# A change to a kernel

A Trainium2 kernel in raw Bass. Each change is traced through the code before it is run; then its result is given, and at the end why.

## The inputs

From the reference program:

~~~python
D_MODEL = 1024
BATCH = 1
SEQ = 256
DEPTH = 2
HEAD_DIM = 64
RET_DIM = D_MODEL // 4
RET_HEADS = RET_DIM // HEAD_DIM
RET_CHUNK = 128
SSD_DIM = D_MODEL // 2
SSD_HEADS = SSD_DIM // HEAD_DIM
SSD_GROUPS = 2
SSD_STATE = 64
SSD_CONV = 4
SSD_CHUNK = 128
SSD_CONV_DIM = SSD_DIM + 2 * SSD_GROUPS * SSD_STATE
SWA_DIM = D_MODEL // 4
SWA_HEADS = SWA_DIM // HEAD_DIM
SWA_KV_HEADS = 2
SWA_KV_DIM = SWA_KV_HEADS * HEAD_DIM
WINDOW = 128
REL_BUCKETS = 32
REL_MAX_DIST = WINDOW
MIX_DIM = RET_DIM + SSD_DIM + SWA_DIM
IN_SIZES = (RET_DIM, RET_DIM, RET_DIM, RET_DIM,
            SSD_DIM, SSD_CONV_DIM, SSD_HEADS,
            SWA_DIM, SWA_KV_DIM, SWA_KV_DIM)
IN_DIM = sum(IN_SIZES)
D_FF = 2816
N_EXPERTS = 8
TOP_K = 2
D_FF_EXPERT = 3584
N_DENSE = (DEPTH + 1) // 2
N_MOE = DEPTH // 2
DEEPNORM_ALPHA = (2 * DEPTH) ** 0.25
DEEPNORM_BETA = (8 * DEPTH) ** -0.25
LN_EPS = 1e-5
CHUNK = 64
N_MEM = 256
MLSTM_HEADS = 4
MLSTM_WIDTH = D_MODEL
QKV_BLOCK = 4
MLSTM_CONV = 4
def setup_inputs(seed=0):
    out = dict(first_inputs(seed))
    for name, value in second_inputs(seed + 1).items():
        if name != "x":
            out[name + "_2"] = value
    return out
def setup_inputs(seed=0):
    import zlib
    import numpy as np
    out = dict(_drawn_inputs(seed))
    spreads = {}
    factors = {'conv_b': 3.517,
     'ssd_norm_w': 2.783,
     'sinks': 7.304,
     'router_b': 4.965,
     'ml_conv_b_2': 3.308,
     'ml_norm_g_2': 6.043,
     'ml_skip_2': 8.0,
     'cv_ln_g_2': 4.883,
     'cv_ln_b_2': 5.718,
     'cv_b_pw_2': 3.518,
     'norm_x_2': 8.0,
     'norm_mem_2': 8.0,
     'norm_ffn_2': 2.706,
     'ffn_b_up_2': 2.691,
     'ffn_dw_b_2': 2.776,
     'final_norm_2': 2.786}
    for name, (base, spread) in spreads.items():
        noise = np.random.default_rng([zlib.crc32(name.encode()), seed]).standard_normal(out[name].shape)
        drawn = base * np.exp(spread * noise) if base else spread * noise
        out[name] = __import__('jax').numpy.asarray(drawn.astype(out[name].dtype))
    for name, factor in factors.items():
        out[name] = (out[name] * factor).astype(out[name].dtype)
    return out
~~~

## The kernel

This version passes the check below. Parts that the changes do not touch are left out, as marked.

~~~python
import math
import numpy as np
import concourse.bass as bass
from concourse import mybir
from contextlib import ExitStack
F32 = mybir.dt.float32
F32R = mybir.dt.float32r
I32 = mybir.dt.int32
ACT = mybir.ActivationFunctionType
ALU = mybir.AluOpType
AX = mybir.AxisListType.X
AP = bass.AP
# ... lines 13 to 21 left out
NRAW = 4
# ... lines 23 to 59 left out
    for nm, r, key in (("b_ada", 48, "b_ada"), ("conv_b", 6, "conv_b"), ("ssd_norm", 4, "ssd_norm_w")):
# ... lines 61 to 65 left out
    for nm, r, key in (("norm_mix", 8, "norm_mix_2"), ("b_in", 48, "b_in_2"), ("ml_conv_b", 8, "ml_conv_b_2"),
                       ("ml_norm_g", 8, "ml_norm_g_2"), ("ml_skip", 8, "ml_skip_2"), ("cv_dw_b", 8, "cv_dw_b_2"),
                       ("cv_ln_g", 8, "cv_ln_g_2"), ("cv_ln_b", 8, "cv_ln_b_2"), ("cv_b_pw", 8, "cv_b_pw_2"),
                       ("norm_x", 8, "norm_x_2"), ("norm_mem", 8, "norm_mem_2"), ("norm_ffn", 8, "norm_ffn_2"),
                       ("ffn_b_up", 44, "ffn_b_up_2"), ("ffn_dw_b", 44, "ffn_dw_b_2")):
        rows.append((two(nm), r, A[key].rearrange("l (r q) -> (l r) q", q=128)))
    for nm, r, key in (("ml_conv_w", 32, "ml_conv_w_2"), ("cv_dw_w", 248, "cv_dw_w_2"), ("ffn_dw_w", 132, "ffn_dw_w_2")):
        rows.append((two(nm), r, A[key].rearrange("l k (r q) -> (l k r) q", q=128)))
    return rows
def u_fm(w, n0, n1, key):
    return [(key, w[:, n:min(n + 256, n1)].rearrange("(c p) n -> p c n", p=128)) for n in range(n0, n1, 256)]
def u_tm(w, k0, k1, key):
    return [(key, w[128 * k:128 * (k + 2), :].rearrange("(c p) n -> p c n", p=128)) for k in range(k0, k1, 2)]
def u_blk(w, n0, n1, key, kc=4):
# ... lines 80 to 94 left out
def u_moe(wg, wu, wd):
    out = []
    for n in range(7 * NEXP + 1):
        x, b = n // 7, n % 7
        if x < NEXP:
            out += u_blk(wg[x], 512 * b, 512 * b + 512, f"moe{x}g") + u_blk(wu[x], 512 * b, 512 * b + 512, f"moe{x}u")
        if n > 0:
# ... lines 102 to 108 stand in the diff
        out += u_fm(w, 2304, 2312, f"in{l}dt") + u_fm(w, 1536, 2304, f"in{l}x") + u_fm(w, 2312, 2568, f"in{l}q")
        out += u_fm(w, 2568, 2696, f"in{l}k") + u_fm(w, 2696, 2824, f"in{l}v")
        for j in range(3):
            out += u_blk(w, 512 * j, 512 * j + 512, f"in{l}r{j}")
        out += u_tm(A["w_out"][l], 0, 8, f"out{l}")
# ... lines 114 to 136 stand in the diff
    def __init__(self, sem, unit=1):
        self.sem, self.unit, self.n, self.total, self.at = sem, unit, 0, 0, {}
    def up(self, *step):
        self.n += self.unit
        self.total = max(self.total, self.n)
        if step:
            assert self.at.setdefault(step, self.n) == self.n, step
        return self.sem, self.unit
# ... lines 145 to 148 left out
    def all(self):
        return self.sem, max(self.total, 1)
# ... lines 151 to 161 left out
def emit_program(nc, ctx, A, out):
    signals = []
    def sig(name, unit=1):
        signals.append(Signal(ctx.enter_context(nc.semaphore(name)), unit))
        return signals[-1]
# ... lines 167 to 181 left out
    PS = ctx.enter_context(nc.psum_tensor("PS", [128, 8, 512], F32))
# ... lines 183 to 188 left out
    def ar(off, *shape):
        n = int(np.prod(shape))
        assert off + n <= ARENA, (off, shape)
        a = AR[:, off:off + n]
        if len(shape) == 2:
            a = a.rearrange("p (a b) -> p a b", a=shape[0])
        if len(shape) == 3:
            a = a.rearrange("p (a b c) -> p a b c", a=shape[0], b=shape[1])
        return a
# ... lines 198 to 215 left out
    SMT = sm(256)
    HSC, HSH = sm(8), sm(8)
    FLAG = sm(1).bitcast(I32)
# ... lines 219 to 226 stand in the diff
    hi, lo, used = sig("hi"), sig("lo"), sig("used")
    pe_fm, act_fm, dve_fm, act_ev, pe_tm = sig("pe_fm"), sig("act_fm"), sig("dve_fm"), sig("act_ev"), sig("pe_tm")
    pe_front, act_front, dve_front = sig("pe_front"), sig("act_front"), sig("dve_front")
    pe_ada, dve_ada = sig("pe_ada"), sig("dve_ada")
    pe_mix, act_mix, dve_mix, pool_mix = sig("pe_mix"), sig("act_mix"), sig("dve_mix"), sig("pool_mix")
    pe_res, act_res, dve_res = sig("pe_res"), sig("act_res"), sig("dve_res")
    act_ffn, dve_ffn = sig("act_ffn"), sig("dve_ffn")
    pe_moe, act_moe, dve_moe = sig("pe_moe"), sig("act_moe"), sig("dve_moe")
    pe_two, act_two, dve_two, pool_two = sig("pe_two"), sig("act_two"), sig("dve_two"), sig("pool_two")
# ... lines 236 to 264 left out
    def pcol(name, i=0):
        o = pc_at[name] + i
        return PC[:, o:o + 1]
    def pcols(name, n, i=0):
        o = pc_at[name] + i
# ... lines 270 to 280 stand in the diff
    ring, slot_of, before, held = [0, 1], [], [], {}
    EARLY = {CH["in0dt"][0]: NRAW + 3, CH["in0x"][2]: NRAW + 4, CH["in0q"][0]: NRAW + 5}
    EARLY_AT = {NRAW + 3: 1536, NRAW + 4: 13602, NRAW + 5: 6144}
# ... lines 284 to 291 stand in the diff
            slot_of.append(EARLY[i])
        else:
            slot_of.append(ring[0])
# ... lines 295 to 301 stand in the diff
        if slot_of[i] < NRAW:
            return RAW[:, slot_of[i], 0:size(i)]
        o = EARLY_AT[slot_of[i]] if i in EARLY else 2048 * (slot_of[i] - NRAW)
        return AR[:, o:o + size(i)]
    def hi_of(i):
        return HI[:, nth[i] % NH, 0:size(i)].rearrange("p (c n) -> p c n", c=plan[i][1].shape[1])
    def lo_of(i):
        return LO[:, nth[i] % NH, 0:size(i)].rearrange("p (c n) -> p c n", c=plan[i][1].shape[1])
# ... lines 310 to 322 stand in the diff
            *raw[slot_of[i]].up(i))
    def split_hi(a):
        n = cursor["hi"]
        cursor["hi"] += 1
        if n < len(halved):
            i = halved[n]
            a.wait_ge(*raw[slot_of[i]](i))
            if n >= NH:
                a.wait_ge(*used(halved[n - NH]))
            a.activation(HI[:, n % NH, 0:size(i)], raw_at(i), ACT.Copy).then_inc(*hi.up(i))
    def split_lo(v):
        m = cursor["lo"]
        cursor["lo"] += 1
        if m < len(halved):
            i = halved[m]
            n = size(i)
            v.wait_ge(*hi(i))
            v.tensor_tensor(LO[:, m % NH, 0:n], raw_at(i), HI[:, m % NH, 0:n].bitcast(F32), ALU.subtract).then_inc(
                *lo.up(i))
# ... lines 342 to 371 left out
    def pe_gemm_fm(t, key, H, L, banks, ready):
        for j, i in enumerate(CH[key]):
            b, nbs = banks[j % len(banks)], max(1, plan[i][1].shape[2] // 128)
            t.wait_ge(*lo(i))
            if j >= len(banks):
                t.wait_ge(*act_ev(key, j - len(banks)))
# ... lines 378 to 386 left out
            z.then_inc(*used.up(i))
    def pe_gemm_tm(t, key, H, L, banks, ready, between=None):
        for j, i in enumerate(CH[key]):
            if between:
                between(j)
            t.wait_ge(*lo(i))
            t.wait_ge(*ready(j))
            mm_down(t, i, lambda c: H[:, 2 * j + c, :], lambda c: L[:, 2 * j + c, :], banks, j == 0, j == 3,
                    key).then_inc(*used.up(i))
# ... lines 396 to 411 left out
    def pe_to_fm(t, tag, src, banks, half=None, order=(0, 1, 2, 3), ready=None):
        for n, cp in enumerate(order):
            b = banks[cp % len(banks)]
            if n >= len(banks):
                t.wait_ge(*dve_fm(tag, "lo", order[n - len(banks)]))
            if half and cp % 2 == 0:
                t.wait_ge(*half(cp // 2))
            if ready:
                t.wait_ge(*ready(cp))
            turn(t, [(PS[:, b, 256 * ci + 128 * tt:256 * ci + 128 * tt + 128],
                      src[:, tt, 128 * (2 * cp + ci):128 * (2 * cp + ci) + 128])
                     for ci in range(2) for tt in range(2)]).then_inc(*pe_fm.up(tag, cp))
    def fm_bank(banks, cp, ci):
        return PS[:, banks[cp % len(banks)], 256 * ci:256 * ci + 256]
    def act_fm_scaled(a, tag, banks, H, scale, order=(0, 1, 2, 3)):
# ... lines 427 to 432 left out
    def dve_fm_scaled(v, tag, banks, H, L, scale, order=(0, 1, 2, 3)):
# ... lines 434 to 443 left out
    def act_fm_biased(a, tag, banks, func, scale, bias, cols=XF):
# ... lines 445 to 450 left out
    def dve_fm_biased(v, tag, H, L, cols=XF):
# ... lines 452 to 475 left out
        a.activation(tt, tt, ACT.Exp, scale=-1.0).then_inc(*sa.up(*step, "exp"))
# ... lines 477 to 506 left out
    ADA, ADA_OF = [], []
    for blocks, cols, slots, accs in (([(0, 0)], 2048, [ar(8192 + 2048 * i, 2048) for i in range(4)], [ar(2304, 2048)]),
                                      ([(0, 1), (0, 2)], 1024, [RAW[:, 2, 0:1024], RAW[:, 2, 1024:2048]], [RAW[:, 3, :]]),
                                      ([(1, 0), (1, 1), (1, 2)], 2048, [ar(8192, 2048), ar(10240, 2048)],
                                       [ar(12288, 2048), ar(14336, 2048)])):
# ... lines 512 to 521 left out
    def ada_load(s, m):
        l, b, k, c0, cols, sl, slot, acc, prev, _ = ADA[m]
# ... lines 524 to 529 left out
    def ada_step(v, m):
        l, b, k, c0, cols, sl, slot, acc, _, acc_user = ADA[m]
# ... lines 532 to 641 left out
        a.activation(COS, ang, ACT.Sin, scale=0.5).then_inc(*act_front.up("cos"))
# ... lines 643 to 748 left out
        for nb in range(2):
# ... lines 750 to 772 left out
    XD = ar(14626, 2, 512)
# ... lines 774 to 783 left out
    mx, ng, den, ek = [SMT[:, 128 + 8 * i:136 + 8 * i] for i in range(4)]
    def halves(a):
        return a.rearrange("p (t h) -> p t h", t=2)
    def pe_mixer1(t, l):
# ... lines 788 to 923 left out
        for k in range(2):
            for h in range(8):
                xv = lambda j: XD[:, j, 64 * h:64 * h + 64]
# ... lines 927 to 952 left out
    def act_mixer1(a, l):
# ... lines 954 to 1053 left out
        for k in range(2):
            a.wait_ge(*dve_mix("gated", l, k))
            for g in range(2):
                z = a.activation(SQR[:, k, 256 * g:256 * g + 256], XS[:, k, 256 * g:256 * g + 256], ACT.Square,
                                 scale=1.0 / 16, accum_out=m4[:, 2 * k + g:2 * k + g + 1])
# ... lines 1059 to 1071 left out
    def dve_mixer1(v, l):
# ... lines 1073 to 1250 left out
        for k in range(2):
            v.wait_ge(*pe_mix("y", l, k))
            v.tensor_tensor(XS[:, k, :], PS[:, 4 + k, :], XS[:, k, :], ALU.add).then_inc(*dve_mix.up())
            v.wait_ge(*act_ev(f"in{l}r2", k))
# ... lines 1255 to 1269 left out
        if l == 1:
            v.wait_ge(*pe_res("rows", "scale", 1))
# ... lines 1272 to 1289 left out
    def pe_ffn(t, key, tag, free_g, free_u, done, before_end):
        n = 0
        for p in range(N_PAIRS + 1):
            if p < N_PAIRS:
                for half, nm in ((0, "g"), (1, "u")):
                    i, b = CH[key + nm][p], (p % 2) * 2 + half
                    t.wait_ge(*lo(i))
                    if p > 1:
                        t.wait_ge(*(free_u(p - 2) if half else free_g(p - 2)))
                    if p + half == 0:
                        for q in range(4):
                            t.wait_ge(*dve_fm(tag, "lo", q))
# ... lines 1302 to 1304 left out
                    mm_fm(t, i, b, X1H, X1L, 1, range(8)).then_inc(*used.up(i))
                    done(n, p)
                    n += 1
            for q in downs(p):
                i = CH[key + "d"][q]
                t.wait_ge(*lo(i))
                t.wait_ge(*dve_ffn(key, "lo", q))
                if q == N_PAIRS - 1:
                    before_end()
                mm_down(t, i, lambda c: RH3[:, q % 3, c, :], lambda c: RL3[:, q % 3, c, :], [4, 5, 6, 7], q == 0,
                        q == N_PAIRS - 1, key + "d").then_inc(*used.up(i))
                done(n, p)
                n += 1
    def act_hidden(a, key, p, src):
        a.wait_ge(*dve_ffn(key, "hid", p))
        if p > 2:
            a.wait_ge(*used(CH[key + "d"][p - 3]))
        a.activation(RH3[:, p % 3].rearrange("p c n -> p (c n)"), src, ACT.Copy).then_inc(*act_ffn.up(key, "hi", p))
    def dve_hidden(v, key, p, src):
        v.wait_ge(*act_ffn(key, "hi", p))
        v.tensor_tensor(RL3[:, p % 3].rearrange("p c n -> p (c n)"), src,
                        RH3[:, p % 3].rearrange("p c n -> p (c n)").bitcast(F32), ALU.subtract).then_inc(
            *dve_ffn.up(key, "lo", p))
    def ada_of(n):
# ... lines 1329 to 1335 stand in the diff
            s.dma_start(MEM[:, k, :], A["mem_2"][0, 128 * k:128 * k + 128, :]).then_inc(*mem_in.up(k))
    def act_memory_squares(a):
        act_squares(a, MEM, lambda k, ns: MSQ[:, k, ns], lambda q: mem_in(1), "mem")
    def dve_memory(v):
        v.wait_ge(*pool_rs("rms", "mem"))
        dve_scale(v, MEM, MEM, RSM, "mem")
    def pe_memory(t):
        t.wait_ge(*dve_two("normed", 1, "mem"))
        t.wait_ge(*act_res("rows", (0, 1), 1))
        for cp in range(4):
            if cp > 1:
                t.wait_ge(*act_front("late", (1, 2)[cp - 2]))
            turn(t, [(PS[:, MEM_BANKS[cp], 256 * ci + 128 * tt:256 * ci + 128 * tt + 128],
                      MEM[:, tt, 128 * (2 * cp + ci):128 * (2 * cp + ci) + 128])
                     for ci in range(2) for tt in range(2)]).then_inc(*pe_fm.up("mem", cp))
    def act_memory(a):
        for cp in range(4):
            a.wait_ge(*pe_fm("mem", cp))
            a.activation(MT[:, 2 * cp:2 * cp + 2, :], PS[:, MEM_BANKS[cp], :].rearrange("p (c n) -> p c n", c=2),
# ... lines 1355 to 1369 stand in the diff
                t.wait_ge(*dve_ffn("ffn", "hid", p - 1))
# ... lines 1371 to 1376 left out
        pe_to_fm(t, ("f", 0), X, [2, 3], lambda nb: dve_res("z", 0, 0, nb))
        pe_ffn(t, "ffn", ("f", 0), lambda p: act_ffn("ffn", "silu", p) if p not in (2, 5) else dve_ada("mod", 3 + p // 3),
               lambda p: dve_ffn("ffn", "hid", p), done, before_end)
    def act_ffn1(a):
# ... lines 1381 to 1383 left out
        for p in range(N_PAIRS):
            split_hi(a)
            split_hi(a)
            a.wait_ge(*used(CH["ffng"][p]))
# ... lines 1388 to 1401 left out
    def dve_ffn1(v):
# ... lines 1403 to 1408 left out
        def hidden(p):
            v.wait_ge(*act_ffn("ffn", "silu", p))
            v.wait_ge(*used(CH["ffnu"][p]))
# ... lines 1412 to 1447 left out
    GL = X1L[:, :, :].rearrange("p a b -> p (a b)").rearrange("p (s c n) -> p s c n", s=2, c=8)
# ... lines 1449 to 1455 stand in the diff
            turn(t, [(PS[:, cp, 256 * ci + 128 * tt:256 * ci + 128 * tt + 128],
# ... lines 1457 to 1459 left out
        t.wait_ge(*misc.all())
# ... lines 1461 to 1471 left out
    def act_router(a):
        a.wait_ge(*dve_res("combined", 1, 0))
        for cp in range(4):
            a.wait_ge(*pe_moe("xf", cp))
            for ci in range(2):
                c = 2 * cp + ci
                z = a.activation(XF[:, c, :], PS[:, cp, 256 * ci:256 * ci + 256], ACT.Identity, bias=HSH[:, c:c + 1],
                                 scale=HSC[:, c:c + 1])
# ... lines 1480 to 1482 left out
    def dve_router(v):
# ... lines 1484 to 1499 left out
        mine, other = view(LGT, [8, 2], [1, 8], [0, 8]), view(LGT, [8, 2], [0, 8], [1, 8])
        low = view(CST[:, C_LOW:C_LOW + 64], [0, 2], [8, 8], [1, 8])
        v.tensor_tensor(CMP, other, mine, ALU.is_gt)
        v.tensor_tensor(CM2, other, mine, ALU.is_equal).then_inc(*dve_moe.up())
# ... lines 1504 to 1613 left out
    def pe_moe_program(t):
# ... lines 1615 to 1618 left out
        for n in range(7 * NEXP + 1):
            x, b = n // 7, n % 7
            for q, nm in ((0, "g"), (1, "u")) if x < NEXP else ():
                bk = 2 * q + n % 2
                for k in range(2):
                    i = CH[f"moe{x}{nm}"][2 * b + k]
                    t.wait_ge(*lo(i))
# ... lines 1626 to 1633 left out
                    z.then_inc(*used.up(i))
# ... lines 1635 to 1641 left out
    def pe_down(t, n):
        x, b = n // 7, n % 7
        for half in range(2):
            i = CH[f"moe{x}d"][2 * b + half]
            t.wait_ge(*lo(i))
# ... lines 1647 to 1656 left out
            z.then_inc(*used.up(i))
# ... lines 1658 to 1663 left out
    def act_hidden_moe(a, n):
        a.wait_ge(*pe_moe("hid", n))
        if n > 2:
            a.wait_ge(*used(CH[f"moe{(n - 3) // 7}d"][2 * ((n - 3) % 7) + 1]))
        a.activation(RHm[:, n % 3], PS[:, 4, :].rearrange("p (c n) -> p c n", c=4), ACT.Copy).then_inc(
            *act_moe.up("hid", n))
    def dve_hidden_moe(v, n):
        v.wait_ge(*act_moe("hid", n))
# ... lines 1672 to 1678 stand in the diff
        act_turn(a, 0)
        for n in range(7 * NEXP + 1):
# ... lines 1681 to 1685 left out
            if x < NEXP:
                split_hi(a)
                a.wait_ge(*used(CH[f"moe{x}g"][2 * b + 1]))
# ... lines 1689 to 1693 left out
                split_hi(a)
# ... lines 1695 to 1701 stand in the diff
        for k in range(2):
# ... lines 1703 to 1707 left out
        for n in range(7 * NEXP + 1):
# ... lines 1709 to 1713 left out
            if x < NEXP:
# ... lines 1715 to 1719 left out
                v.wait_ge(*used(CH[f"moe{x}u"][2 * b + 1]))
# ... lines 1721 to 1730 left out
    def dve_y(v, x):
        if x > 1:
            v.wait_ge(*pe_moe("scatter", x - 2, 3))
        for nb in range(2):
            ns = slice(512 * nb, 512 * nb + 512)
            v.wait_ge(*(pe_moe("lastdown") if (x, nb) == (7, 0) else used(CH[f"moe{x}d"][13])))
            z = v.tensor_tensor(YE[:, x % 2, ns], PS[:, 5 + nb, :], GB2[:, ns], ALU.mult)
        z.then_inc(*dve_moe.up("y", x))
# ... lines 1739 to 1744 stand in the diff
                dve_scatter(v, 7, 2 * k + nb)
                v.wait_ge(*dve_moe("scatter", 7, 2 * k + nb))
# ... lines 1747 to 1751 left out
            v.wait_ge(*gains(1, 1, 1))
# ... lines 1753 to 1772 left out
    def sp_rest(s):
# ... lines 1774 to 1787 left out
        s.wait_ge(*dve_rest("scatter", 7, 3))
# ... lines 1789 to 1854 left out
    def dve_rest_body(v):
        for x in range(NEXP):
# ... lines 1857 to 1865 left out
            for q in range(4):
                k, ns = q // 2, slice(512 * (q % 2), 512 * (q % 2) + 512)
                v.wait_ge(*pe_rest("scatter", x, q))
                v.tensor_tensor(X[:, k, ns], X[:, k, ns], PS[:, 7, :], ALU.add).then_inc(
                    *dve_rest.up("scatter", x, q))
        v.wait_ge(*dve_rest("scatter", 7, 3))
# ... lines 1872 to 1892 left out
    MF = ar(12552, 8, 256)
    KT, VM = ar(4336, 8, 256), ar(6408, 2, 1024)
    YM, GT = SZ2, ar(8456, 8, 256)
    UT = ar(14600, 2, 1024)
# ... lines 1897 to 1903 left out
    def act_small(a):
        for l in range(2):
            a.dma_start(WG[:, l], A["ml_w_gate_2"][l].rearrange("(c p) n -> p c n", p=128)).then_inc(*small_in.up())
            for j, nm in enumerate(("ml_wq_2", "ml_wk_2", "ml_wv_2")):
                a.dma_start(WB[:, 3 * l + j, :].rearrange("p (c d) -> p c d", d=4),
                            A[nm][l].rearrange("(c n) k d -> (n k) c d", n=32)).then_inc(*small_in.up())
# ... lines 1910 to 1921 left out
        for nb in range(2):
# ... lines 1923 to 1929 left out
    def fm_places(l):
        order = [(f"in2{l}m", j) for j in range(4)]
# ... lines 1932 to 1939 stand in the diff
        ready = lambda tag: lambda q: dve_fm((tag, l), "lo", q)
        places = fm_places(l)
        def chunk(key, j, H, L, first=None, middle=None):
            i, (b, prev) = CH[key][j], places[key, j]
            t.wait_ge(*lo(i))
            if prev:
                t.wait_ge(*act_ev(*prev))
# ... lines 1947 to 1954 left out
            mm_fm(t, i, b, H, L, 1, range(8)).then_inc(*used.up(i))
        def values_rows(q):
            k, hf = q // 2, q % 2
            if q == 0:
                t.wait_ge(*dve_two("bd", 2, l))
                t.wait_ge(*act_ev(f"in2{l}m", 3))
# ... lines 1961 to 1965 left out
            z.then_inc(*pe_two.up("vt", q, l))
        def product(j, cp, src, off, earlier):
# ... lines 1968 to 1973 left out
            z.then_inc(*pe_two.up("qkv", j, cp, l))
        def gates(j, part, first, last):
            for k in range(2):
                for n, c in enumerate(part):
                    src = (QF, KF, VF)[j]
# ... lines 1979 to 1984 stand in the diff
        chunk(f"in2{l}a", 0, X1H, X1L)
# ... lines 1986 to 2017 left out
        for h in range(4):
# ... lines 2019 to 2025 left out
            z.then_inc(*pe_two.up("scores", h, l))
# ... lines 2027 to 2030 left out
        t.matmul(PS[:, 2, 8:16], tri, SPF[:, 8:16], start=False, stop=True).then_inc(*pe_two.up("cumsum", l))
# ... lines 2032 to 2035 left out
        def highest(hs):
            for h in hs:
                if h == 2:
                    t.wait_ge(*dve_two("norm", l))
                t.matmul(PS[:, 3 - h // 2, 256 * (h % 2):256 * (h % 2) + 256], view(ident[0:4, h:h + 1], [0, 128]), MR,
                         start=True, stop=True).then_inc(*pe_two.up("maxall", h, l))
# ... lines 2042 to 2047 left out
        def values():
# ... lines 2049 to 2053 left out
            z.then_inc(*pe_two.up("den", l))
            for h in range(4):
# ... lines 2056 to 2058 left out
                t.matmul(PS[:, SB[h], 256:512], EE[:, h, 256:384], val(1), start=False, stop=True).then_inc(
                    *pe_two.up("values", h, l))
        chunk(f"in2{l}z", 3, X1H, X1L, middle=values)
# ... lines 2062 to 2064 left out
        t.wait_ge(*act_two("den", l))
        t.wait_ge(*dve_two("heads", l))
# ... lines 2067 to 2081 stand in the diff
            w = raw_at(i).rearrange("p (c n) -> p c n", c=8)
            for k in range(2):
                for c in range(8):
                    z = t.matmul(PS[:, b, 256 * k:256 * k + 256], MF[:, c, 128 * k:128 * k + 128], w[:, c, :],
                                 start=(c == 0), stop=(c == 7))
            z.then_inc(*used.up(i))
        t.wait_ge(*act_two("memory", l))
        keys(0)
# ... lines 2090 to 2096 stand in the diff
            t.wait_ge(*dve_two("tap", 2 * cp, 30, l))
            t.wait_ge(*dve_two("tap", 2 * cp + 1, 30, l))
# ... lines 2099 to 2111 stand in the diff
        pe_gemm_tm(t, f"out2{l}", X1H, X1L, [4, 5, 6, 7], lambda j: dve_two("mergedlo", j, l))
        rows_of_values(2, 2)
        pe_to_fm(t, ("nx", l), XN, [4, 5, 6, 7], lambda nb: dve_two("normed", nb, "x", l))
# ... lines 2115 to 2120 stand in the diff
                    z = t.matmul(PS[:, 4 + h, 256 * k:256 * k + 256], QTx[:, c, 128 * k:128 * k + 128], KT[:, c, :],
                                 start=(c == 2 * h), stop=(c == 2 * h + 1))
            z.then_inc(*pe_two.up("xs", h, l))
        rows_of_values(3, 0)
        for h in range(4):
# ... lines 2126 to 2129 left out
            turn(t, [(PS[:, b, 256 * n_ + 128 * k:256 * n_ + 128 * k + 128],
                      P4[:, h, 256 * k + 128 * n_:256 * k + 128 * n_ + 128])
                     for n_ in range(2) for k in range(2)]).then_inc(*pe_two.up("xpt", h, l))
        for h in range(4):
            t.wait_ge(*act_two("xpt", h, l))
            t.wait_ge(*act_ev(f"xv{l}", h))
# ... lines 2136 to 2138 left out
                                 VM[:, n_, 256 * h + 128 * dc:256 * h + 128 * dc + 128], PTx[:, h, 256 * n_:256 * n_ + 256],
                                 start=(n_ == 0), stop=(n_ == 1))
# ... lines 2141 to 2146 stand in the diff
               lambda n, p: None, lambda: None)
    def xn(k, ns):
        return XN[:, k, ns]
    def act_layer2(a, l):
        places = fm_places(l)
        def ev_bias(key, j, dst, func, name, off, pad=0):
            a.wait_ge(*used(CH[key][j]))
# ... lines 2154 to 2157 left out
            z.then_inc(*act_ev.up(key, j))
        def ev_copy(key, j, dst, bank):
            a.wait_ge(*used(CH[key][j]))
            a.activation(dst[:, 2 * j:2 * j + 2, :], PS[:, bank, :].rearrange("p (c n) -> p c n", c=2),
                         ACT.Copy).then_inc(*act_ev.up(key, j))
        def ev_vt(q):
            a.wait_ge(*pe_two("vt", q, l))
            a.activation(VT[:, q // 2, 512 * (q % 2):512 * (q % 2) + 512], PS[:, 4 + q % 2, :], ACT.Copy).then_inc(
                *act_two.up("vt", q, l))
        def ev_qkv(j, cp, dst):
            a.wait_ge(*pe_two("qkv", j, cp, l))
# ... lines 2169 to 2178 left out
        def first_taps(j):
            a.wait_ge(*dve_two("glu", j, l))
            for c in (2 * j, 2 * j + 1):
# ... lines 2182 to 2191 stand in the diff
            a.wait_ge(*act_ev(f"in2{l}m", j))
            for c in (2 * j, 2 * j + 1):
                z = a.activation(XC[:, c, :], XM[:, c, 0:256], ACT.Identity, bias=pcol(f"ml_conv_b{l}", c),
                                 scale=pcol(f"ml_conv_w{l}", c))
# ... lines 2196 to 2199 left out
        ev_vt(0)
# ... lines 2201 to 2206 stand in the diff
        ev_vt(2)
# ... lines 2208 to 2212 left out
        a.wait_ge(*pe_two("gates", 2, 3, l))
# ... lines 2214 to 2223 left out
        for cp in range(4):
# ... lines 2225 to 2230 stand in the diff
        a.wait_ge(*dve_two("norm", l))
# ... lines 2232 to 2237 left out
        a.wait_ge(*pe_two("den", l))
# ... lines 2239 to 2241 left out
        for c in range(8):
            z = a.activation(XC[:, c, :], XC[:, c, :], ACT.Copy, scale=pcol(f"ml_skip{l}", c))
        z.then_inc(*act_two.up("skip", l))
        def ev_values(j, bank):
            a.wait_ge(*used(CH[f"xv{l}"][j]))
            a.activation(VM[:, :, 256 * j:256 * j + 256], PS[:, bank, :].rearrange("p (k n) -> p k n", k=2),
                         ACT.Copy).then_inc(*act_ev.up(f"xv{l}", j))
# ... lines 2249 to 2255 stand in the diff
        ev_bias(f"in2{l}s", 3, GS, ACT.Sigmoid, f"b_in{l}", 32)
        split_hi(a)
        ev_copy(f"xk{l}", 0, KT, places[f"xk{l}", 0][0])
# ... lines 2259 to 2268 stand in the diff
            a.activation(UT[:, :, 256 * cp:256 * cp + 256], PS[:, FOUR[cp], :].rearrange("p (t n) -> p t n", t=2),
                         ACT.Copy).then_inc(*act_two.up("ut", cp, l))
# ... lines 2271 to 2284 stand in the diff
            a.activation(X1H[:, 2 * j:2 * j + 2, :], YM[:, 2 * j:2 * j + 2, :], ACT.Copy).then_inc(
# ... lines 2286 to 2290 left out
        act_fm_scaled(a, ("nx", l), [4, 5, 6, 7], X1H, lambda c: pcol(f"norm_x{l}", c))
        ev_values(2, 2)
# ... lines 2293 to 2303 left out
        ev_values(3, 0)
        for h in range(4):
            a.wait_ge(*pe_two("xpt", h, l))
            a.activation(PTx[:, h, :], PS[:, 2 + h % 2, :], ACT.Copy).then_inc(*act_two.up("xpt", h, l))
        for h in range(4):
            a.wait_ge(*pe_two("xo", h, l))
            a.activation(X2H[:, 2 * h:2 * h + 2, :], PS[:, 4 + h, :].rearrange("p (c n) -> p c n", c=2),
# ... lines 2311 to 2317 stand in the diff
        a.wait_ge(*pool_two("ffnpad", l))
        for p in range(N_PAIRS):
            for q, nm in ((0, "g"), (1, "u")):
                a.wait_ge(*used(CH[key + nm][p]))
# ... lines 2322 to 2337 left out
    def dve_layer2(v, l):
# ... lines 2339 to 2359 left out
        def glu(j):
            v.wait_ge(*act_ev(f"in2{l}g", j))
# ... lines 2362 to 2366 left out
        v.wait_ge(*small_in.all())
# ... lines 2368 to 2426 left out
        for h in range(4):
            v.wait_ge(*pe_two("scores", h, l))
# ... lines 2429 to 2440 left out
        for h in range(4):
            v.wait_ge(*pe_two("values", h, l))
# ... lines 2443 to 2466 left out
        v.wait_ge(*act_ev(f"in2{l}z", 3))
# ... lines 2468 to 2484 left out
        def gate_ym(j):
            v.wait_ge(*act_ev(f"mld{l}", j))
# ... lines 2487 to 2498 left out
        gate_ym(3)
# ... lines 2500 to 2505 stand in the diff
                z = v.bn_stats(STT[:, k, 6 * i:6 * i + 6], UT[:, k, 512 * i:512 * i + 512])
# ... lines 2507 to 2513 left out
        v.wait_ge(*pool_rs("ut", l))
# ... lines 2515 to 2522 stand in the diff
            o, ym = YC[:, 2 * j:2 * j + 2, :], YM[:, 2 * j:2 * j + 2, :]
            v.wait_ge(*act_ev(f"in2{l}t", 3))
            v.wait_ge(*act_ev(f"cvp{l}", j))
# ... lines 2526 to 2545 left out
        def highest(h):
            v.wait_ge(*pe_two("xs", h, l))
# ... lines 2548 to 2578 left out
        key = f"ff2{l}"
# ... lines 2580 to 2666 left out
    def gpsimd_program(g):
# ... lines 2668 to 2670 left out
        for l in range(2):
            g.wait_ge(*dve_fm(("h", l), "lo", 3))
# ... lines 2673 to 2681 left out
    def gpsimd_program2(g):
        pool_last_norm(g)
        for l in range(2):
            pool_rms(g, "mix", l)
            g.wait_ge(*dve_fm(("n1", l), "lo", 3))
# ... lines 2687 to 2691 left out
            pool_rsqrt(g, RS, MV[:, :, 1], LN_EPS, "ut", l)
            pool_rms(g, "x", l)
            pool_rms(g, "ffn", l)
            g.wait_ge(*dve_fm(("nf", l), "lo", 3))
# ... lines 2696 to 2698 left out
                  14: (11, 12), 15: (13, 14), 16: (15,)}
# ... lines 2700 to 2710 stand in the diff
                ada_load(s, ADA1 + 1)
# ... lines 2712 to 2731 left out
    def sync_program2(s):
        sp_stream(s, moe_last + 6, len(plan))
        s.wait_ge(*dve_two("attx", 3, 1))
        s.dma_start(FN, AP(A["final_norm_2"].tensor, A["final_norm_2"].offset, [[0, 128], [1, D]])).then_inc(*fin_in.up())
        for k in range(2):
            s.wait_ge(*dve_two("done", k, 1))
            s.dma_start(out[0, 128 * k:128 * k + 128, :], XN[:, k, :]).then_inc(*stored.up())
        s.wait_ge(*stored.all())
# ... lines 2740 to 2792 left out
    arrays, A = {}, {}
# ... lines 2794 to 2796 left out
        A[name] = nc.dram_tensor(f"in_{name}_dram", a.shape, mybir.dt.from_np(a.dtype), kind="ExternalInput").ap()
# ... lines 2798 to 2804 left out
~~~

## The check

Each version is built for the chip and then run in the instruction-level simulator with its race detector on. The run must end, and the outputs must be finite and agree with the reference within bounds. A version can fail by a data race, a semaphore race, a deadlock, NaN or inf, wrong values, a read of memory that it has not written, or a refusal by the build. The simulator fills memory that was never written with NaN and refuses most reads of bytes that still belong to an earlier tile.

## Change 1, to the kernel above

~~~diff
--- before.py
+++ after.py
@@ -102,7 +102,11 @@
             x, b = (n - 1) // 7, (n - 1) % 7
             out += u_tm(wd[x], 4 * b, 4 * b + 4, f"moe{x}d")
     return out
-def stream_plan(A):
+EARLY_KEYS = ((0, 1), (0, 2), (0, 3), (1, 2), (1, 3))
+def stream_plan(A, mem):
+    def early(n):
+        l, j = EARLY_KEYS[n]
+        return u_fm(A["xa_wk_2"][l], 256 * j, 256 * j + 256, "ek")
     out = []
     for l in range(2):
         w = A["w_in"][l]
@@ -114,23 +118,30 @@
         if l == 0:
             out += u_ffn(A["ffn_w_gate"][0], A["ffn_w_up"][0], A["ffn_w_down"][0], 0, "ffn")
         else:
+            out += [("mf", mem)] + early(0)
             out += u_moe(A["expert_w_gate"][0], A["expert_w_up"][0], A["expert_w_down"][0])
     for l in range(2):
         w = A["w_in_2"][l]
-        out += u_fm(w, 0, 1024, f"in2{l}m")
+        if l == 0:
+            out += u_fm(w, 0, 256, "in20m") + [("mf", mem)] + early(1) + early(2) + u_fm(w, 256, 1024, "in20m")
+        else:
+            out += early(4) + u_fm(w, 0, 1024, "in21m")
         for n in range(0, 1024, 256):
             out += u_fm(w, 2048 + n, 2304 + n, f"in2{l}a") + u_fm(w, 3072 + n, 3328 + n, f"in2{l}g")
         out += u_fm(w, 1024, 2048, f"in2{l}z") + u_fm(w, 4096, 5120, f"in2{l}s")
         wk, wv = A["xa_wk_2"][l], A["xa_wv_2"][l]
         out += u_fm(wk, 0, 256, f"xk{l}") + u_fm(A["ml_w_down_2"][l], 0, 1024, f"mld{l}")
-        out += u_fm(wk, 256, 512, f"xk{l}") + u_fm(w, 5120, 6144, f"in2{l}t")
-        out += u_fm(wk, 512, 1024, f"xk{l}") + u_fm(wv, 0, 512, f"xv{l}")
+        if l == 1:
+            out += u_fm(wk, 256, 512, "xk1")
+        out += u_fm(w, 5120, 6144, f"in2{l}t") + u_fm(wv, 0, 512, f"xv{l}")
         out += u_fm(A["cv_w_pw_2"][l], 0, 1024, f"cvp{l}")
         out += u_tm(A["w_out_2"][l], 0, 8, f"out2{l}")
         out += u_fm(wv, 512, 768, f"xv{l}")
         out += u_fm(A["xa_wq_2"][l], 0, 1024, f"xq{l}")
         out += u_fm(wv, 768, 1024, f"xv{l}")
         out += u_tm(A["xa_wo_2"][l], 0, 8, f"xo{l}")
+        if l == 0:
+            out += early(3)
         out += u_ffn(A["ffn_w_up_2"][l], A["ffn_w_up_2"][l], A["ffn_w_down_2"][l], D_FF, f"ff2{l}")
     return out
 class Signal:
@@ -219,8 +230,8 @@
     cst0, cst, hot, xin, small = sig("cst0", 16), sig("cst", 16), sig("hot", 16), sig("xin", 16), sig("small", 16)
     par0, par, par_late = sig("par0", 16), sig("par", 16), sig("par_late", 16)
     misc, bias_out, bias_in = sig("misc", 16), sig("bias_out", 16), sig("bias_in", 16)
-    gains, mem_in, mem_out, mf_in, small_in, fin_in, stored = (
-        sig("gains", 16), sig("mem_in", 16), sig("mem_out", 16), sig("mf_in", 16), sig("small_in", 16), sig("fin_in", 16),
+    gains, mem_in, mem_out, mf_in, keys_out, keys_in, small_in, fin_in, stored = (
+        sig("gains", 16), sig("mem_in", 16), sig("mem_out", 16), sig("mf_in", 16), sig("keys_out", 16), sig("keys_in", 16), sig("small_in", 16), sig("fin_in", 16),
         sig("stored", 16))
     raw = [sig(f"raw{i}", 16) for i in range(NRAW + 6)]
     ada_in = [sig(f"ada{i}", 16) for i in range(6)]
@@ -270,11 +281,13 @@
         return PC[:, o:o + n]
     def modc(l, part, c):
         return MOD[:, l, 8 * part + c:8 * part + c + 1]
-    plan = stream_plan(A)
+    mem_cols, early_cols = nc.dram_tensor("scr_mem", [128, 2048], F32), nc.dram_tensor("scr_keys", [5, 128, 512], F32)
+    plan = stream_plan(A, mem_cols[:].rearrange("p (c n) -> p c n", c=8))
     CH = {}
     for i, u in enumerate(plan):
         CH.setdefault(u[0], []).append(i)
-    whole = {i for l in range(2) for key in (f"xk{l}", f"xv{l}") for i in CH[key]}
+    whole = {i for key in ("xk0", "xv0", "xk1", "xv1", "ek", "mf") for i in CH[key]}
+    last_use = {CH["mf"][0]: CH["ek"][0], CH["mf"][1]: CH["ek"][2]}
     halved = [i for i in range(len(plan)) if i not in whole]
     nth = {i: n for n, i in enumerate(halved)}
     moe_first, moe_last = CH["moe0g"][0], CH["moe7d"][-1]
@@ -284,8 +297,8 @@
     for i in range(len(plan)):
         if i == CH["ffng"][0]:
             ring += [2, 3]
-        if i == moe_first:
-            ring += [NRAW, NRAW + 1, NRAW + 2]
+        if i == moe_first + 4:
+            ring = [NRAW, NRAW + 1, NRAW + 2] + ring
         if i == moe_last + 1:
             ring = [r for r in ring if r < NRAW]
         if i in EARLY:
@@ -295,7 +308,6 @@
             ring.append(ring.pop(0))
         before.append(held.get(slot_of[i]))
         held[slot_of[i]] = i
-    extra_first = min(i for i in range(len(plan)) if slot_of[i] >= NRAW and i not in EARLY)
     def size(i):
         return plan[i][1].shape[1] * plan[i][1].shape[2]
     def raw_at(i):
@@ -310,13 +322,15 @@
     cursor = {"hi": 0, "lo": 0}
     def load(s, i):
         if before[i] is not None:
-            s.wait_ge(*(used if before[i] in whole else lo)(before[i]))
+            s.wait_ge(*(used if before[i] in whole else lo)(last_use.get(before[i], before[i])))
         elif slot_of[i] in (2, 3):
             s.wait_ge(*dve_ada("step", ADA1 - 1))
             s.wait_ge(*pe_ada("sum", 2))
         elif slot_of[i] == NRAW + 4:
             s.wait_ge(*dve_ada("step", 7))
-        elif slot_of[i] == NRAW:
+        if i == CH["mf"][0]:
+            s.wait_ge(*mem_out.all())
+        if slot_of[i] == NRAW and before[i] is None:
             s.wait_ge(*dve_moe("selected"))
             s.wait_ge(*pe_moe("ranked"))
         s.dma_start(raw_at(i).rearrange("p (c n) -> p c n", c=plan[i][1].shape[1]), plan[i][1]).then_inc(
@@ -1329,7 +1343,6 @@
         return ADA1 + n - (n > 8) - (n > 17) - (n > 26)
     MEM, MSQ, MT = ar(8192, 2, 1024), ar(10240, 2, 1024), ar(13602, 8, 256)
     MEM_BANKS = (0, 1, 3, 2)
-    mem_cols = nc.dram_tensor("scr_mem", [128, 2048], F32)
     def sp_memory(s):
         s.wait_ge(*dve_ada("step", len(ADA) - 1))
         for k in range(2):
@@ -1355,15 +1368,40 @@
                          ACT.Copy).then_inc(*act_fm.up("mem", cp))
         a.wait_ge(*act_fm("mem", 3))
         a.dma_start(mem_cols[:], MT.rearrange("p c n -> p (c n)")).then_inc(*mem_out.up())
-    def sp_memory_cols(s, l):
-        s.wait_ge(*mem_out.all())
-        s.wait_ge(*pe_two("scores", 3, l))
-        s.dma_start(MF.rearrange("p c n -> p (c n)"), mem_cols[:]).then_inc(*mf_in.up(l))
-    def act_memory_cols(a, l):
-        a.wait_ge(*mf_in(l))
+    def sp_memory_cols(s, tag, free):
+        s.wait_ge(*free)
+        s.dma_start(MF.rearrange("p c n -> p (c n)"), mem_cols[:]).then_inc(*mf_in.up(tag))
+    def act_memory_cols(a, tag, l, arrived, cols):
+        a.wait_ge(*arrived)
         for c in range(8):
-            z = a.activation(MF[:, c, :], MF[:, c, :], ACT.Copy, scale=pcol(f"norm_mem{l}", c))
-        z.then_inc(*act_two.up("memory", l))
+            z = a.activation(cols[:, c, :], cols[:, c, :], ACT.Copy, scale=pcol(f"norm_mem{l}", c))
+        z.then_inc(*act_two.up("memory", tag))
+    def raw_cols(i):
+        return raw_at(i).rearrange("p (c n) -> p c n", c=8)
+    def pe_keys(t, i, cols, bank):
+        t.wait_ge(*raw[slot_of[i]](i))
+        w = raw_cols(i)
+        for nb in range(2):
+            for c in range(8):
+                z = t.matmul(PS[:, bank, 256 * nb:256 * nb + 256], w[:, c, 128 * nb:128 * nb + 128], cols[:, c, :],
+                             start=(c == 0), stop=(c == 7))
+        z.then_inc(*used.up(i))
+    EARLY_ROOM = [ar(o, 512) for o in (16128, 11528, 12040, 11528, 12040)]
+    def act_early(a, n, bank):
+        a.wait_ge(*used(CH["ek"][n]))
+        if n > 2:
+            a.wait_ge(*keys_out(n - 1))
+        a.activation(EARLY_ROOM[n], PS[:, bank, :], ACT.Copy).then_inc(*act_ev.up("ek", n))
+    def act_early_out(a, n):
+        a.wait_ge(*act_ev("ek", n))
+        a.dma_start(early_cols[n], EARLY_ROOM[n]).then_inc(*keys_out.up(n))
+    def sp_early_keys(s, l):
+        mine = [n for n in range(5) if EARLY_KEYS[n][0] == l]
+        s.wait_ge(*pe_two("values", 3, l))
+        s.wait_ge(*keys_out(mine[-1]))
+        for n in mine:
+            j = EARLY_KEYS[n][1]
+            s.dma_start(KT[:, 2 * j:2 * j + 2, :].rearrange("p c n -> p (c n)"), early_cols[n]).then_inc(*keys_in.up(n))
     def pe_ffn1(t):
         def done(n, p):
             if n in (9, 18, 28):
@@ -1449,7 +1487,10 @@
     RHm = X2H[:, :, :].rearrange("p a b -> p (a b)").rearrange("p (s c n) -> p s c n", s=4, c=4)
     RLm = X2L[:, :, :].rearrange("p a b -> p (a b)").rearrange("p (s c n) -> p s c n", s=4, c=4)
     def pe_router(t):
+        t.wait_ge(*act_two("memory", "router"))
+        pe_keys(t, CH["ek"][0], raw_cols(CH["mf"][0]), 3)
         t.wait_ge(*act_res("rows", "gate", 1))
+        t.wait_ge(*act_ev("ek", 0))
         for cp in range(4):
             if cp % 2 == 0:
                 t.wait_ge(*dve_res("z", 1, 0, cp // 2))
@@ -1672,7 +1713,10 @@
         v.tensor_tensor(RLm[:, n % 3], PS[:, 4, :].rearrange("p (c n) -> p c n", c=4), RHm[:, n % 3].bitcast(F32),
                         ALU.subtract).then_inc(*dve_moe.up("hidlo", n))
     def act_moe_program(a):
+        act_memory_cols(a, "router", 0, raw[slot_of[CH["mf"][0]]](CH["mf"][0]), raw_cols(CH["mf"][0]))
+        act_early(a, 0, 3)
         act_router(a)
+        act_early_out(a, 0)
         split_hi(a)
         act_gather(a, 0, 0)
         act_gather(a, 0, 1)
@@ -1695,7 +1739,9 @@
                 act_between(a, x, b, "u")
             if n > 0:
                 split_hi(a)
+            if 0 < n < 56:
                 split_hi(a)
+        act_memory_cols(a, "experts", 0, raw[slot_of[CH["mf"][1]]](CH["mf"][1]), raw_cols(CH["mf"][1]))
     def dve_moe_program(v):
         dve_router(v)
         dve_select(v, 0)
@@ -1739,6 +1785,10 @@
     def pe_last_scatter(t):
         for q in range(4):
             pe_scatter(t, 7, q)
+        t.wait_ge(*act_two("memory", "experts"))
+        pe_keys(t, CH["ek"][1], raw_cols(CH["mf"][1]), 4)
+        t.wait_ge(*dve_moe("scatter", 7, 2))
+        pe_keys(t, CH["ek"][2], raw_cols(CH["mf"][1]), 2)
     def dve_last_norm(v):
         for k in range(2):
             for nb in range(2):
@@ -1932,8 +1982,8 @@
         order += [(f"in2{l}{nm}", j) for j in range(4) for nm in "ag"]
         order += [(f"in2{l}z", j) for j in range(4)] + [(f"in2{l}s", j) for j in range(4)]
         order += [(f"xk{l}", 0)] + [(f"mld{l}", j) for j in range(4)]
-        order += [(f"xk{l}", 1)] + [(f"in2{l}t", j) for j in range(4)]
-        order += [(f"xk{l}", 2), (f"xk{l}", 3), (f"xv{l}", 0), (f"xv{l}", 1)] + [(f"cvp{l}", j) for j in range(4)]
+        order += ([(f"xk{l}", 1)] if l else []) + [(f"in2{l}t", j) for j in range(4)]
+        order += [(f"xv{l}", 0), (f"xv{l}", 1)] + [(f"cvp{l}", j) for j in range(4)]
         return {at: (n % 2, order[n - 2] if n > 1 else None) for n, at in enumerate(order)}
     FOUR = [2, 3, 4, 5]
     def pe_layer2(t, l):
@@ -1979,6 +2029,10 @@
                     z = t.matmul(PS[:, 6 + k, 0:8], src[:, c % 4 if j == 2 else c, 128 * k:128 * k + 128],
                                  WG[:, l, 8 * j + c, :], start=first and n == 0, stop=last and n == len(part) - 1)
             z.then_inc(*pe_two.up("gates", j, part[-1], l))
+        if l == 0:
+            t.wait_ge(*act_ev("ek", 1))
+        else:
+            pe_keys(t, CH["ek"][4], MF, 2)
         pe_to_fm(t, ("n1", l), XN, [4, 5, 6, 7], lambda nb: dve_two("normed", nb, "mix", l))
         for j in range(4):
             chunk(f"in2{l}m", j, X1H, X1L, first=ready("n1") if j == 0 else None)
@@ -2067,15 +2121,9 @@
         pe_to_fm(t, ("ht", l), HT, FOUR)
         chunk(f"in2{l}s", 3, X1H, X1L)
         def keys(j):
-            i, (b, prev) = CH[f"xk{l}"][j], places[f"xk{l}", j]
-            t.wait_ge(*raw[slot_of[i]](i))
+            b, prev = places[f"xk{l}", j]
             t.wait_ge(*act_ev(*prev))
-            w = raw_at(i).rearrange("p (c n) -> p c n", c=8)
-            for nb in range(2):
-                for c in range(8):
-                    z = t.matmul(PS[:, b, 256 * nb:256 * nb + 256], w[:, c, 128 * nb:128 * nb + 128], MF[:, c, :],
-                                 start=(c == 0), stop=(c == 7))
-            z.then_inc(*used.up(i))
+            pe_keys(t, CH[f"xk{l}"][j], MF, b)
         def rows_of_values(j, b):
             i = CH[f"xv{l}"][j]
             t.wait_ge(*raw[slot_of[i]](i))
@@ -2090,7 +2138,8 @@
         chunk(f"mld{l}", 0, X2H, X2L, first=ready("ht"))
         for j in range(1, 4):
             chunk(f"mld{l}", j, X2H, X2L)
-        keys(1)
+        if l == 1:
+            keys(1)
         for j in range(4):
             chunk(f"in2{l}t", j, X1H, X1L)
         for cp in range(4):
@@ -2099,13 +2148,12 @@
             turn(t, [(PS[:, FOUR[cp], 256 * tt + 128 * ci:256 * tt + 128 * ci + 128],
                       UC[:, 2 * cp + ci, 128 * tt:128 * tt + 128]) for ci in range(2) for tt in range(2)]).then_inc(
                 *pe_two.up("ut", cp, l))
-        keys(2)
-        keys(3)
-        t.wait_ge(*dve_two("utn", l))
-        pe_to_fm(t, ("ut", l), UT, FOUR)
         for j in range(2):
             t.wait_ge(*act_ev(*places[f"xv{l}", j][1]))
             rows_of_values(j, places[f"xv{l}", j][0])
+            if j == 0:
+                t.wait_ge(*dve_two("utn", l))
+                pe_to_fm(t, ("ut", l), UT, FOUR)
         chunk(f"cvp{l}", 0, X2H, X2L, first=ready("ut"))
         for j in range(1, 4):
             chunk(f"cvp{l}", j, X2H, X2L)
@@ -2115,6 +2163,7 @@
         t.wait_ge(*act_ev(f"cvp{l}", 3))
         pe_gemm_fm(t, f"xq{l}", X1H, X1L, [0, 1], ready("nx"))
         t.wait_ge(*act_ev(f"xq{l}", 3))
+        t.wait_ge(*keys_in(4 if l else 2))
         for h in range(4):
             for k in range(2):
                 for c in (2 * h, 2 * h + 1):
@@ -2141,6 +2190,9 @@
             z.then_inc(*pe_two.up("xo", h, l))
         t.wait_ge(*dve_two("xolo", 3, l))
         pe_gemm_tm(t, f"xo{l}", X2H, X2L, [4, 5, 6, 7], lambda j: dve_two("xolo", j, l))
+        if l == 0:
+            t.wait_ge(*act_two("memory", "next"))
+            pe_keys(t, CH["ek"][3], MF, 2)
         pe_to_fm(t, ("nf", l), XN, [4, 5, 6, 7], lambda nb: dve_two("normed", nb, "ffn", l))
         key = f"ff2{l}"
         pe_ffn(t, key, ("nf", l), lambda p: act_ffn(key, "pad", p, 0), lambda p: act_ffn(key, "pad", p, 1),
@@ -2182,10 +2234,15 @@
                 z = a.activation(UC[:, c, :], UP[:, c, 0:256], ACT.Identity, bias=pcol(f"cv_dw_b{l}", c),
                                  scale=pcol(f"cv_dw_w{l}", c))
             z.then_inc(*act_two.up("tap", j, l))
+        if l == 0:
+            act_early(a, 1, 4)
+            act_early_out(a, 1)
         act_squares(a, X, xn, lambda q: dve_two("ffnx", q, 0) if l else dve_res("x", 1, 1, q), "mix", l)
+        n = 4 if l else 2
+        act_early(a, n, 2)
+        act_early_out(a, n)
         act_fm_scaled(a, ("n1", l), [4, 5, 6, 7], X1H, lambda c: pcol(f"norm_mix{l}", c))
-        if l == 1:
-            split_hi(a)
+        split_hi(a)
         a.wait_ge(*pool_two("xmpad", l))
         for j in range(4):
             ev_bias(f"in2{l}m", j, XM, ACT.Identity, f"b_in{l}", 0, 3)
@@ -2201,6 +2258,8 @@
         ev_vt(1)
         first_taps(0)
         ev_a(1)
+        if l == 0:
+            a.wait_ge(*keys_out(0))
         ev_qkv(2, 0, VF[:, 0:2, :])
         ev_qkv(2, 1, VF[:, 2:4, :])
         ev_g(1)
@@ -2225,6 +2284,7 @@
             ev_qkv(1, cp, KF[:, 2 * cp:2 * cp + 2, :])
         first_taps(3)
         act_softplus(a, act_two, dve_two, soft, "soft", l)
+        a.wait_ge(*keys_out(4 if l else 2))
         for j in range(2):
             ev_bias(f"in2{l}z", j, SZ2, ACT.Silu, f"b_in{l}", 8)
             split_hi(a)
@@ -2249,7 +2309,7 @@
         for j in range(2):
             ev_bias(f"in2{l}s", j, GS, ACT.Sigmoid, f"b_in{l}", 32)
             split_hi(a)
-        act_memory_cols(a, l)
+        act_memory_cols(a, l, l, mf_in(l), MF)
         ev_bias(f"in2{l}s", 2, GS, ACT.Sigmoid, f"b_in{l}", 32)
         split_hi(a)
         act_to_fm(a, ("ht", l), X2H, XC)
@@ -2259,10 +2319,11 @@
         for j in range(4):
             ev_copy(f"mld{l}", j, YM, places[f"mld{l}", j][0])
             split_hi(a)
-        ev_copy(f"xk{l}", 1, KT, places[f"xk{l}", 1][0])
+        if l == 1:
+            ev_copy("xk1", 1, KT, places["xk1", 1][0])
         for j in range(4):
             ev_bias(f"in2{l}t", j, GT, ACT.Sigmoid, f"b_in{l}", 40)
-            if j == 0:
+            if j < 3:
                 split_hi(a)
         def ev_ut(cp):
             a.wait_ge(*pe_two("ut", cp, l))
@@ -2271,14 +2332,10 @@
         a.wait_ge(*dve_two("ymgate", 3, l))
         for cp in range(4):
             ev_ut(cp)
-        for j in (2, 3):
-            ev_copy(f"xk{l}", j, KT, places[f"xk{l}", j][0])
-            split_hi(a)
+        ev_values(0, places[f"xv{l}", 0][0])
+        split_hi(a)
         act_fm_biased(a, ("ut", l), FOUR, ACT.Silu, lambda c: pcol(f"cv_ln_g{l}", c), lambda c: pcol(f"cv_ln_b{l}", c), UC)
-        for j in range(2):
-            ev_values(j, places[f"xv{l}", j][0])
-            if j == 0:
-                split_hi(a)
+        ev_values(1, places[f"xv{l}", 1][0])
         for j in range(4):
             ev_bias(f"cvp{l}", j, YC, ACT.Identity, f"cv_b_pw{l}", 0)
             a.wait_ge(*dve_two("merged", j, l))
@@ -2311,7 +2368,12 @@
                          ACT.Copy).then_inc(*act_two.up("xo", h, l))
         for _ in range(3):
             split_hi(a)
+        if l == 0:
+            act_memory_cols(a, "next", 1, mf_in("next"), MF)
         act_squares(a, X, xn, lambda q: dve_two("attx", q, l), "ffn", l)
+        if l == 0:
+            act_early(a, 3, 2)
+            act_early_out(a, 3)
         act_fm_scaled(a, ("nf", l), [4, 5, 6, 7], X1H, lambda c: pcol(f"norm_ffn{l}", c))
         split_hi(a)
         key = f"ff2{l}"
@@ -2500,6 +2562,8 @@
         conv_taps(12)
         split_lo(v)
         conv_taps(240)
+        split_lo(v)
+        split_lo(v)
         def ut_stats(i):
             v.wait_ge(*act_two("ut", 2 * i + 1, l))
             for k in range(2):
@@ -2515,8 +2579,6 @@
         for k in range(2):
             z = v.tensor_scalar(UT[:, k, :], UT[:, k, :], MV[:, k, 0:1], RS[:, k:k + 1], ALU.subtract, ALU.mult)
         z.then_inc(*dve_two.up("utn", l))
-        split_lo(v)
-        split_lo(v)
         dve_fm_biased(v, ("ut", l), X2H, X2L, UC)
         split_lo(v)
         for j in range(4):
@@ -2700,11 +2762,15 @@
     def sp_stream(s, first, last):
         for i in range(first, last):
             for l in range(2):
-                if i == (extra_first if l else CH["out0"][3] + 1):
+                if i == (moe_first if l else CH["out0"][3] + 1):
                     s.wait_ge(*dve_fm(("mix", l), "lo", 3))
                     sp_gains(s, l, 0)
                 if i == CH[f"in2{l}s"][1]:
-                    sp_memory_cols(s, l)
+                    sp_memory_cols(s, l, pe_two("scores", 3, l))
+                if i == CH[f"mld{l}"][2]:
+                    sp_early_keys(s, l)
+            if i == CH["ek"][3]:
+                sp_memory_cols(s, "next", used(CH["xv0"][3]))
             n = i - CH["ffng"][0] - 8
             if n == -1:
                 ada_load(s, ADA1)
~~~

### Trace

1. The hunks in order.
- `EARLY_KEYS` and `stream_plan(A, mem)`: key chunks move into "ek" units, "mf" units are added, and the xk lists shrink.
- `keys_out` and `keys_in`: new semaphores, unit 16.
- `scr_mem` is created earlier; `scr_keys` [5,128,512] is new; `whole` and `last_use` change.
- The ring grows at `moe_first + 4` with the new slots in front; `load` changes its waits.
- `sp_memory_cols`, `act_memory_cols`, `pe_keys`, `EARLY_ROOM`, `act_early`, `act_early_out` and `sp_early_keys` are new or parametrised.
- Router: ek0 in bank 3. Last scatter: ek1 in bank 4 and ek2 in bank 2. Layer start: ek4 in bank 2. Layer 0 tail: ek3 in bank 2.
- `fm_places`, the xk/xv order, split placement, the KT reload and the SP stream positions change.

2. Key coverage. Layer 0 formerly streamed xk chunks 0,1,2,3. Now xk0 holds 0, and ek0, ek1, ek2 carry (0,1), (0,2), (0,3). Layer 1 has xk1 holding 0 and 1, with ek3, ek4 carrying (1,2), (1,3). `keys(1)` is now called only for l == 1, matching `places["xk1", 1]`. Each ek unit is `rearrange` to [128, 8, 256], so `size` is 2048, one raw slot. Each product is 2 x 256 = 512 fp32, one bank. All eight keys are present.

3. Does the "mf" unit fit the raw format? `mem_cols[:]` [128,2048] becomes [128,8,256], again 2048 words. The plain matmul takes `cols` and `w` as the removed `keys` did. mf0 is loaded after `mem_out.all()`; mf1 follows on the same SP program after that wait. DRAM is written before it is read.

4. Can a raw slot holding mf be overwritten while in use? `last_use` maps mf0 to ek0 and mf1 to ek2, and `load` waits on `used(ek0)` or `used(ek2)`. `pe_keys` attaches that increment to its last matmul. The in-place scaling by ACT precedes the matmul through `act_two("memory", tag)`. This closes.

5. Ring. At `moe_first + 4` slots 4,5,6 are put in front. The first load into slot 4 has `before` None, so it waits on `dve_moe("selected")` and `pe_moe("ranked")`; slots 5 and 6 follow it on SP. The router units mf0 and ek0 stay below NRAW, as do the four first expert chunks. The later `slot_of[i] == NRAW and before[i] is None` keeps the selection wait to the first use.

6. Split counts. Removed in `act_moe_program`: one split at n = 56. Added in layer 0: one after the "n1" scaling, formerly only for l == 1. In the later part, one split under t, two beside xk2/xk3 and one beside xv0 made four; now j = 0,1,2 give three and xv0 gives one, again four. DVE's two `split_lo` calls move earlier, before `ut_stats`, with no change in number. Their hi splits are at t1 and t2, ahead of the ACT `ev_ut` work that `ut_stats` needs, so there is no cycle from that move. The exact DVE position at the MoE end is left out.

7. PSUM. Last scatter: ek2 in bank 2 waits on `dve_moe("scatter", 7, 2)`. `pe_layer2` for l == 0 waits on `act_ev("ek", 1)` before bank 4 is reused. The router waits on `act_ev("ek", 0)` before bank 3 is rewritten. ek2 in bank 2 is read by ACT before the "n1" scaling, and later chunks need that scaling. The preceding bank 3 and bank 4 users partly lie in omitted lines; nothing printed contradicts them.

8. Rooms. Room 0 is [16128,16640); rooms 1 and 3 are [11528,12040); rooms 2 and 4 are [12040,12552), ending exactly where MF starts at 12552. UT is [14600,16648) and overlaps room 0, but ACT waits for keys later. KT [4336,6384) is untouched by rooms. The owners of the bytes under VF and SZ2 stand in omitted lines; the added waits before VF and before the z columns guard them.

9. mf_in counts. The issue order is layer 0 (16), "next" (32), layer 1 (48). "next" is issued only after `used(CH["xv0"][3])`, by which PE has passed `act_two("memory", 0)`, which follows ACT's `mf_in(0)`. Layer 1's load waits on scores of layer 1, after ek3 and the "next" scaling. Each partial target is therefore met by one load only.

10. keys_out counts. In ACT order the increments are numbered ek0: 16, ek1: 32, ek2: 48, ek3: 64, ek4: 80.
- `act_early_out(a, 0)` is issued right after `act_router`.
- At the start of layer 0, `act_early_out(a, 1)` and, after the squares, `act_early_out(a, 2)` are issued.
- Only after `ev_a(1)` comes `if l == 0: a.wait_ge(*keys_out(0))`, a wait for 16.

11. Is DMA 0 known complete before DMAs 1 and 2 are issued? `act_early(a, 1, 4)` waits on `used(CH["ek"][1])`, and the `if n > 2` guard skips `keys_out` for n = 1 and n = 2. `act_early_out` then waits only on `act_ev("ek", n)`, an ACT instruction. `sp_early_keys` waits on `keys_out(2)` much later, after `pe_two("values", 3, 0)`. `keys_out` is a new name, so earlier unchanged code cannot wait on it. Three DMAs of +16 each can thus be outstanding on one semaphore at the wait for 16.

12. Does the shared ACT queue order them? The Trainium skill's DMA page says completion is not FIFO per issuing engine. It also says that when DMAs in flight share a semaphore, early engine completions of a later one can fill the count of an earlier one. Seven engines of DMA 1 plus nine of DMA 0 reach 16 while room 0 is still being read. The wait for 16 can be met by different increments.

13. The other waits on it. `keys_out(2)` = 48 needs all three DMAs, since DMA 3 is issued only after `act_early(a, 3, 2)` has waited on it. `keys_out(3)` = 64 comes before DMA 4, and `keys_out(4)` = 80 is the total. `keys_in(2)` = 48 and `keys_in(4)` = 80 are also full sets. Only the wait for 16 is exposed.

14. Weighing. Values, coverage and split counts agree, and no cycle follows from the printed lines. The wait on `keys_out(0)` lacks an order against the increments for keys 1 and 2 on every schedule, though in time DMA 0 would normally be finished long before. The following VF write could also race with DMA 0's read, but the ambiguous wait comes first. The forecast is a semaphore race at `keys_out(0)`; the remaining doubt is how the detector treats completions far apart in time.

Verdict before the run: it fails with a semaphore race (chance of passing: 30 in 100).

### Result

The version failed with a semaphore race.

~~~text
SemaphoreRace: Activation (I-17042) waits for semaphore $115 keys_out >= 16, which can be met by Activation (I-1654) (incremented it to 16) and also by Activation (I-16963) (incremented it to 48): on hardware the wait may pass after either.
~~~

## Trying a fix

Steps 10 to 12 found this: I-17042 is the `keys_out(0)` wait before VF, I-1654 (to 16) is key 0's DMA, I-16963 (to 48) is key 2's. The repair needs that wait before key 1's DMA, so later increments follow it on the Activation queue.

~~~diff
--- before.py
+++ after.py
@@ -2236,4 +2236,5 @@
             z.then_inc(*act_two.up("tap", j, l))
         if l == 0:
+            a.wait_ge(*keys_out(0))
             act_early(a, 1, 4)
             act_early_out(a, 1)
@@ -2259,6 +2260,4 @@
         first_taps(0)
         ev_a(1)
-        if l == 0:
-            a.wait_ge(*keys_out(0))
         ev_qkv(2, 0, VF[:, 0:2, :])
         ev_qkv(2, 1, VF[:, 2:4, :])
~~~

At the moved wait only key 0's DMA has been issued, so 16 means its full set, and keys 1 and 2 increment after it. VF is still written later on the same queue. No count changes, and DMA 0 depends only on earlier work, so no cycle arises. `keys_out(2)` and later targets remain full sets. The remaining risk is a fault hidden behind this one, most likely arena bytes whose owners stand in left-out lines. Chance of passing: 77 in 100.

The patched version passed the check.

The pass confirms the cause: with the wait for 16 moved before `act_early(a, 1, 4)`, that total can come only from key 0's DMA. This cures the fault. The text before the run says that the repair needs this move, which is too strict: by the same rule, a wait for 48 at the old place would count all three DMAs, and key 3's DMA is issued after it. The move gives up the overlap of DMA 0 with the ACT work and the DMAs that lie between the new and the old place of the wait. Keys 1 and 2 may still overlap, which is safe because no wait targets 32. The patched version was not run on a chip.

## Why change 1 failed

An increment that a wait did not count is safe if it is ordered after that wait or after the increments that the wait counted. The increments of keys 1 and 2 were ordered after neither, since their DMAs were issued before the wait for 16 and without a wait on DMA 0. Before the change `ev_copy` put these keys straight into `KT`, with no DMA to count.

On a chip, early engine completions of a later DMA could fill the count, by the Trainium skill's DMA page. Actual damage is doubtful, since key 0 was issued a whole expert phase earlier and the layout of `VF` is not printed.

The trace in hindsight. The forecast was right, and steps 10 to 12 decided it. One claim in step 8 is false: the added wait before `VF` did not guard those bytes against DMA 0, since other increments could meet it. Step 13 correctly limits the exposure to that wait. Steps 6, 7 and 8 rested partly on left-out lines. The doubt in step 14 about completions far apart in time is settled: the detector goes by order and reports them. The second fault named there, the `VF` write against DMA 0's read, depends on an unprinted layout. The patched version does not have it, because ACT waits for 16 before it issues key 1 and writes `VF` later in the same queue.

To carry over. When a wait targets an early total of a shared semaphore, check that every increment it does not count is ordered after the wait, or after the increments that it counts. A long gap in time between two DMAs gives no such order.
